# A change to a kernel

A Trainium2 kernel in raw Bass. Each change is traced through the code before it is run; then its result is given, and at the end why.

## The inputs

From the reference program:

~~~python
D_MODEL = 1024
BATCH = 1
SEQ = 1024
DEPTH = 1
D_MIX = D_MODEL
SB_HEAD_DIM = 64
D_SB = D_MIX // 2
SB_HEADS = D_SB // SB_HEAD_DIM
BLOCK_Q = 128
D_LRU = D_MIX // 4
LRU_BLOCKS = 4
LRU_BLOCK = D_LRU // LRU_BLOCKS
LRU_CONV_WIDTH = 4
LRU_C = 8.0
D_CONF = D_MIX // 4
CONF_CONV_WIDTH = 31
D_IN = 3 * D_SB + 2 * D_LRU + 2 * D_CONF
N_GROUPS = 4
EXPERTS_PER_GROUP = 8
N_EXPERTS = N_GROUPS * EXPERTS_PER_GROUP
TOP_K_FINE = 2
D_EXPERT = D_MODEL // 2
MOE_BLOCK = 256
EPS = 1e-6
DEPTH_2 = 2
GRID_W = 64
CTX_LEN = 256
DEEPNORM_ALPHA = (2 * DEPTH_2) ** 0.25
DEEPNORM_BETA = (8 * DEPTH_2) ** -0.25
LN_EPS = 1e-6
N_EVEN = (DEPTH_2 + 1) // 2
N_ODD = DEPTH_2 // 2
GLA_HEADS = 4
GLA_DK = 64
GLA_DV = 128
GLA_QK_W = GLA_HEADS * GLA_DK
GLA_V_W = GLA_HEADS * GLA_DV
GLA_GATE_RANK = 16
GLA_TAU = 16.0
GLA_CHUNK = 64
MLA_HEADS = 8
MLA_NOPE = 64
MLA_ROPE = 32
MLA_V = 64
MLA_Q_RANK = 256
MLA_KV_RANK = 128
MLA_V_W = MLA_HEADS * MLA_V
MLA_SCALE = (MLA_NOPE + MLA_ROPE) ** -0.5
def setup_inputs(seed=0):
    out = dict(first_inputs(seed))
    for name, value in second_inputs(seed + 1).items():
        if name != "x":
            out[name + "_2"] = value
    return out
def setup_inputs(seed=0):
    import zlib
    import numpy as np
    out = dict(_drawn_inputs(seed))
    spreads = {}
    factors = {'k_norm_g': 2.785,
     'lru_ba': 8.0,
     'lru_bx': 6.201,
     'conf_ln_b': 4.255,
     'conf_pw_b': 2.903,
     'ctx_2': 8.0,
     'c_ctx_2': 4.153,
     'ada_b_2': 5.148,
     'gla_b_2': 8.0,
     'gla_norm_g_2': 8.0,
     'mla_q_norm_g_2': 8.0,
     'mla_w_uq_2': 6.905,
     'mla_kv_norm_g_2': 8.0,
     'sgu_b_2': 4.841}
    for name, (base, spread) in spreads.items():
        noise = np.random.default_rng([zlib.crc32(name.encode()), seed]).standard_normal(out[name].shape)
        drawn = base * np.exp(spread * noise) if base else spread * noise
        out[name] = jnp.asarray(drawn.astype(out[name].dtype))
    for name, factor in factors.items():
        out[name] = (out[name] * factor).astype(out[name].dtype)
    return out
~~~

## The kernel

This version passes the check below. Parts that the changes do not touch are left out, as marked.

~~~python
from contextlib import ExitStack
import concourse.bass as bass
from concourse import mybir
F32 = mybir.dt.float32
F32R = mybir.dt.float32r
I32 = mybir.dt.int32
U32 = mybir.dt.uint32
ALU = mybir.AluOpType
ACT = mybir.ActivationFunctionType
AX = mybir.AxisListType.X
ADD, SUB, MUL, MAX, MIN = ALU.add, ALU.subtract, ALU.mult, ALU.max, ALU.min
EPS = 1e-6
class Signal:
    settled = False
    def __init__(self, sem, step):
        self.sem, self.step, self.n, self.count = sem, step, 0, {}
    def up(self, *key):
        self.n += self.step
        assert not Signal.settled or self.count[key] == self.n, (self.sem, key)
        self.count[key] = self.n
        return self.sem, self.step
    def at(self, *key):
        return self.sem, self.count[key] if Signal.settled else self.count.get(key, 0)
class Later:
    def __init__(self, base, stage):
        self.base, self.stage = base, stage
    def up(self, *key):
        return self.base.up(self.stage, *key)
    def at(self, *key):
        return self.base.at(self.stage, *key)
# ... lines 31 to 39 left out
class On:
    def __init__(self, e):
        self.e, self.had = e, {}
    def wait_ge(self, sem, value):
        if value > self.had.get(id(sem), 0):
            self.had[id(sem)] = value
            self.e.wait_ge(sem, value)
# ... lines 47 to 49 left out
class Ring:
    def __init__(self, banks):
        self.banks, self.bank, self.before, self.empty = banks, {}, {}, {}
        self.start()
    def start(self):
        self.at, self.held = {}, {}
    def take(self, key, order):
        n = self.at.get(order, 0)
        self.at[order] = n + 1
        return self.take_bank(key, order[n % len(order)])
    def take_bank(self, key, b):
        self.bank[key] = b
        self.before[key] = self.held.get(b)
        self.held[b] = key
        return self.banks[b]
    def ps(self, *key):
        return self.banks[self.bank[key]]
# ... lines 67 to 70 left out
class Two:
    def __init__(self, hi, lo):
        self.hi, self.lo = hi, lo
T = 1024
NT = 8
D = 1024
CAP = 128
NEXP = 32
# ... lines 79 to 118 left out
def build(nc, A, out):
    constants_at = {}
    at = 0
# ... lines 122 to 128 left out
    with ctx:
        MEM = ctx.enter_context(nc.sbuf_tensor("mem", [128, 401 * K4 // 2], F32))
        mem_at = nc.sbuf_base - 401 * K4 * 2
        CS = ctx.enter_context(nc.sbuf_tensor("cst", [128, NC - 256], F32))
        SM = ctx.enter_context(nc.sbuf_tensor("small", [128, 534], F32))
        PSM = ctx.enter_context(nc.psum_tensor("psm", [128, 8, 512], F32))
        PB = Ring([PSM[:, i, :] for i in range(8)])
        banks = PB.banks
        sigs = []
        def sig(name, step=1):
            sigs.append(Signal(ctx.enter_context(nc.semaphore(name)), step))
            return sigs[-1]
        def load(name):
            return sig(name, 16)
        def mem(kb, shape, p=128):
# ... lines 144 to 154 left out
        def rounded(kb, n):
            if (kb, n) not in rounds:
                rounds[kb, n] = nc.alloc_sbuf_tensor_at(f"r{len(rounds)}", [128, n], F32R,
                                                        offset=mem_at + round(kb * 1024))[:, :]
            return rounds[kb, n]
        def cst(name):
            o, n = constants_at[name]
            return CS[:, o:o + n]
# ... lines 163 to 170 left out
        def mm3(p, o, l, r, c, ls, rs, first, last):
            mm(p, o, l.hi[c][:, ls], r.hi[c][:, rs], first, False)
            mm(p, o, l.hi[c][:, ls], r.lo[c][:, rs], False, False)
            return mm(p, o, l.lo[c][:, ls], r.hi[c][:, rs], False, last)
        ALL = (0, 1, 2, 3, 4, 5, 6, 7)
        def take(p, *key, order=ALL):
            ps = PB.take(key, order)
            for count in PB.emptied(*key):
                p.wait_ge(*count)
            return ps
# ... lines 181 to 191 left out
        LN_EXP = "natural_log_exp_and_others"
# ... lines 193 to 195 left out
        X = mem(0, [NT, D])
# ... lines 197 to 199 left out
        class Pieces:
            def __init__(self, name, pieces, loads):
# ... lines 202 to 210 left out
            def rows(self, kb, srcs, R, n):
                w = R // 2 * n
                hi, lo = [], []
# ... lines 214 to 224 left out
            def fetch(self, p, i, *first):
                kb, srcs, R, n = self.pieces[i]
                for count in first:
                    p.wait_ge(*count)
                if self.prior[i] in self.free:
                    p.wait_ge(*self.free[self.prior[i]])
                for j, (src, o, m) in enumerate(srcs):
                    p.e.dma_start(mem(kb + 8, [R, n])[:, :, o:o + m], src).then_inc(*self.loads[kb].up(self.name, i, j))
# ... lines 233 to 237 left out
            def split_scalar(self, p, i):
                kb, _, R, n = self.pieces[i]
                w = R // 2 * n
                p.wait_ge(*self.landed(i))
                for q in range(2):
                    h, _ = self.halves(kb, w, q)
                    p.e.activation(h, mem(kb + 8, [R * n])[:, w * q:w * q + w], ACT.Copy).then_inc(*self.hi_done.up(i, q))
            def split_vector(self, p, i):
                kb, _, R, n = self.pieces[i]
                w = R // 2 * n
                p.wait_ge(*self.landed(i))
                for q in range(2):
                    h, l = self.halves(kb, w, q)
                    p.wait_ge(*self.hi_done.at(i, q))
                    p.e.tensor_tensor(l, mem(kb + 8, [R * n])[:, w * q:w * q + w], h.bitcast(F32), SUB
                                      ).then_inc(*self.lo_done.up(i, q))
        slot_in = {kb: load(f"slot{kb}_in") for kb in (64, 72, 80, 88, 96, 104, 112, 128, 144, 147, 160)}
        def piece(kb, src, col, n=256):
# ... lines 256 to 258 left out
        def joined(a, b):
            return Two(a.hi + b.hi, a.lo + b.lo)
        def proj3(p, key, w, col, src, t0, m=128, n=512, order=ALL):
# ... lines 262 to 271 left out
        def bn_row(p, s, i, src, arrived=None):
            if arrived is not None:
                p.wait_ge(*arrived)
            b = bnb[:, 12 * (i % 2):12 * (i % 2) + 12]
            p.e.bn_stats(b[:, 0:6], src[:, 0:512])
# ... lines 277 to 292 stand in the diff
                        p.wait_ge(*count)
                    bn_row(p, self.dve, i, self.get(i))
                self.mean_square_vector(p, q)
            def mean_square_vector(self, p, q=None):
                a, b = self.part(q)[0], self.part(q)[-1] + 1
# ... lines 298 to 301 left out
            def stats_scalar(self, p, q=None):
                a, b = self.part(q)[0], self.part(q)[-1] + 1
                if not self.center:
                    p.wait_ge(*self.dve.at("ms", q))
                    src = sq8[:, a:b]
                else:
                    p.wait_ge(*self.dve.at("mv", b - 1))
                    src = mvv[:, a:b, 1]
                rsqrt(p, rs8[:, a:b], src, 1, self.act, "rs", q).then_inc(*self.act.up("rs", q))
            def center_vector(self, p, q=None):
                a, b = self.part(q)[0], self.part(q)[-1] + 1
                p.wait_ge(*self.act.at("rs", q))
                p.e.scalar_tensor_tensor(nb8[:, a:b], mvv[:, a:b, 0], -1.0, rs8[:, a:b], MUL, MUL).then_inc(*self.dve.up("nb", q))
            def norm_vector(self, p, q=None):
                if self.center:
# ... lines 317 to 322 stand in the diff
                        o = p.e.tensor_scalar(self.tmp[i], self.get(i), rs8[:, i:i + 1], None, MUL)
                    o.then_inc(*self.dve.up("norm", i))
            def norm_scalar(self, p, q=None):
                if self.center:
# ... lines 327 to 356 stand in the diff
                                   self.act, "mod", q, c)
                        o = p.e.activation(h, src, ACT.Copy)
                    o.then_inc(*self.act.up("hi", q, c))
            def mod_vector(self, p, q, c, m):
                src = PB.ps(self.name, q, c)[:, 0:128 * m]
                p.wait_ge(*self.pe.at(q, c))
                p.e.tensor_scalar(src, src, self.scale[:, c:c + 1], self.shift[:, c:c + 1], MUL, ADD).then_inc(*self.dve.up("mod", q, c))
# ... lines 364 to 372 stand in the diff
                        o = p.e.scalar_tensor_tensor(l, src, self.scale[:, c:c + 1], h.bitcast(F32), MUL, SUB)
                    else:
                        o = p.e.tensor_tensor(l, src, h.bitcast(F32), SUB)
                    o.then_inc(*self.dve.up("lo", q, c))
                    PB.frees((self.name, q, c), self.dve.at("lo", q, c))
        consts_in, columns_in, gates_in, g1_in = load("consts_in"), load("columns_in"), load("gates_in"), load("g1_in")
        x_in = [load(f"x{i}_in") for i in range(NT)]
# ... lines 380 to 722 left out
        AZ = (7,)
# ... lines 724 to 766 left out
                rsqrt(p, CR, PB.ps("cs", half), 256, conf_act, "r", half).then_inc(*conf_act.up("r", half))
# ... lines 768 to 1054 left out
            rsqrt(p, NR[3 * half + t], PB.ps("on", half, t), 128 * (j1 - j0), on_act, half, t).then_inc(*on_act.up("r", half, t))
# ... lines 1056 to 1067 left out
                    p.e.tensor_tensor(YL[j][:, s0], yt(j)[:, s0], YH[j][:, s0].bitcast(F32), SUB).then_inc(*on_dve.up("lo", half, j))
# ... lines 1069 to 1085 left out
        def w_out_vector(p):
# ... lines 1087 to 1089 left out
            for i in range(NT):
                p.wait_ge(*x_in[i].at("again"))
                for q in range(2):
                    s_ = slice(512 * q, 512 * q + 512)
# ... lines 1094 to 1105 left out
        ADA_AT = [(144, 152), (184.5, 104), (64, 72), (80, 88), (160, 168), (112, 120), (184.5, 176), (64, 72), (80, 88), (160, 168), (112, 120),
# ... lines 1107 to 1120 left out
        def ada_fetch(p, i):
# ... lines 1122 to 1127 left out
            for h in range(2):
                dst, n0 = mem(ADA_AT[i][h], [2048]), 2048 * g
# ... lines 1130 to 1168 left out
        h2d = nc.dram_tensor("h2d", [T, D], F32).ap()
        y2d = nc.dram_tensor("y2d", [2 * T, D], F32).ap()
# ... lines 1171 to 1259 left out
        G1, G2 = small(8), small(8)
# ... lines 1261 to 1265 left out
        EI = small(16).bitcast(I32)
# ... lines 1267 to 1273 left out
            p.then(p.e.tensor_tensor(o, o, iota, ADD), rt_dve, "at", *key)
# ... lines 1275 to 1278 left out
            p.then(p.e.tensor_scalar(o, o, 12582912.0, None, ADD), rt_dve, "rounded", *key)
            p.then(p.e.tensor_scalar(o, o, 12582912.0, None, SUB), rt_dve, "whole", *key)
        def router_vector(p):
# ... lines 1282 to 1297 left out
            p.then(e.tensor_tensor(LM, LF, mask, MUL), rt_dve, "kept")
            p.then(e.tensor_tensor(LM, LM, pen, ADD), rt_dve, "group")
# ... lines 1300 to 1331 left out
            p.then(e.tensor_tensor(OV, OV, BO.unsqueeze(1).broadcast_to([128, 8, 32]), MUL), rt_dve, "moved")
# ... lines 1333 to 1335 left out
                p.then(e.tensor_tensor(OV, PO, o, MUL), rt_dve, "of", k)
# ... lines 1337 to 1344 left out
            for i in range(4):
                s_ = slice(4 * i, 4 * i + 4)
# ... lines 1347 to 1388 left out
        def rows_pool(p):
            p.wait_ge(*n2_dve.at("h", 7))
            p.e.memset(XGB[0], 0.0).then_inc(*moe_pool.up(0))
            p.wait_ge(*ada_pe.at(11))
            p.e.memset(XGB[1], 0.0).then_inc(*moe_pool.up(1))
        RING = [96, 64, 80, 112, 128, 144, 160]
        GW, UW, DW = ("exp_w_gate", 8, 512), ("exp_w_up", 8, 512), ("exp_w_down", 4, 1024)
        turns = [(0, GW)]
        for e in range(NEXP):
            turns += [(e, UW), (e + 1, GW), (e, DW)]
        pieces, place = [], {}
        for e, (nm, c, n) in turns:
            if e < NEXP:
                for q in range(2):
                    r = slice(c // 2 * q, c // 2 * q + c // 2)
                    place[nm, e, q] = len(pieces)
# ... lines 1405 to 1418 stand in the diff
        def cols(parts, n):
# ... lines 1420 to 1438 left out
        def scatter(p, n):
            k = n % 2
            p.wait_ge(*rt_dve.at("rows"))
            p.wait_ge(*moe_act.at("y", n, 1))
            p.e.indirect_dma_start(out=y2d, out_offset=bass.IndirectOffsetOnAxis(ap=TROW[:, n:n + 1].bitcast(U32), axis=0),
                                   in_=YBE[k], in_offset=None, bounds_check=2 * T - 1, oob_is_err=False).then_inc(*y_out[k].up(n))
        def experts_pool(p):
# ... lines 1446 to 1451 left out
            for e in range(2, NEXP):
# ... lines 1453 to 1460 stand in the diff
            for e in range(NEXP):
                product_tensor(p, e, 1, (lambda: turn_tensor(p, e + 1)) if e + 1 < NEXP else None)
                if e + 1 < NEXP:
# ... lines 1464 to 1469 stand in the diff
            p.wait_ge(*rows_in[k].at(n))
            for q in range(2):
                ps = take_bank(p, q, "x", n, q)
                for c in range(4):
                    last = p.e.transpose(ps[:, 128 * c:128 * c + 128], XGB[k][:, 4 * q + c::8], cst("ident"))
                last.then_inc(*moe_pe.up("x", n, q))
        def product_tensor(p, n, v, middle):
            hi, lo = cols(XH[n % 2][0:2], 4), cols(XH[n % 2][2:4], 4)
# ... lines 1478 to 1516 left out
        def experts_scalar(p):
# ... lines 1518 to 1523 left out
            for e in range(NEXP):
                product_scalar(p, e, 1, (lambda: turn_scalar(p, e + 1)) if e + 1 < NEXP else None)
# ... lines 1526 to 1532 stand in the diff
                        down_scalar(p, e)
        def turn_scalar(p, n):
            for q in range(2):
                p.wait_ge(*moe_pe.at("x", n, q))
                if n >= 2:
                    p.wait_ge(*moe_pe.at("gu", n - 2, 1, 1))
# ... lines 1539 to 1548 left out
                p.e.activation(SGB[n % 2], PB.ps("gu", n, 0), ACT.Silu).then_inc(*moe_act.up("silu", n))
                PB.frees(("gu", n, 0), moe_act.at("silu", n))
        def turn_hidden_scalar(p, n):
# ... lines 1552 to 1554 left out
            p.e.activation(HH[n % 2][0], PB.ps("h", n), ACT.Copy).then_inc(*moe_act.up("h", n))
        def down_scalar(p, n):
# ... lines 1557 to 1559 left out
            for o in range(2):
                p.wait_ge(*moe_pe.at("y", n, 1, o))
                p.e.activation(YBE[k][:, 512 * o:512 * o + 512], PB.ps("y", n, o), ACT.Copy).then_inc(*moe_act.up("y", n, o))
                PB.frees(("y", n, o), moe_act.at("y", n, o))
        def experts_vector(p):
            p.wait_ge(*ada_out.at(11))
# ... lines 1566 to 1571 stand in the diff
                else:
# ... lines 1573 to 1575 left out
        def turn_vector(p, n):
            for q in range(2):
                l = XH[n % 2][2 + q]
                p.wait_ge(*moe_act.at("x", n, q))
                if n >= 2:
                    p.wait_ge(*moe_pe.at("gu", n - 2, 1, 1))
                p.e.tensor_tensor(l, PB.ps("x", n, q), XH[n % 2][q].bitcast(F32), SUB).then_inc(*moe_dve.up("x", n, q))
                PB.frees(("x", n, q), moe_dve.at("x", n, q))
        def product_vector(p, n, v, middle):
            for q in range(2):
                ahead_vector(p, place[("exp_w_gate", "exp_w_up")[v], n, q])
# ... lines 1587 to 1598 stand in the diff
            if n >= 2:
# ... lines 1600 to 1627 stand in the diff
                    p.wait_ge(*ov_pe.at("y", b - 1, 1))
                expert = p.e.value_load(EI[0:1, b:b + 1], min_val=0, max_val=31)
                for v, (nm, c, n) in enumerate((GW, UW, DW)):
# ... lines 1631 to 1641 stand in the diff
                    overflow_scatter(p, b - 1)
            overflow_scatter(p, NOV - 1)
        def overflow_scatter(p, b):
            k = b % 2
            p.wait_ge(*ov_act.at("y", b))
            p.wait_ge(*ov_dve.at("y", b))
# ... lines 1648 to 1653 stand in the diff
                for q in range(2):
# ... lines 1655 to 1661 stand in the diff
                    p.wait_ge(*ov_dve.at("x", b, 1))
                    if b:
                        p.wait_ge(*(ov_dve.at("hd", b - 1) if v else ov_act.at("silu", b - 1)))
                    for c in range(8):
                        last = mm(p, banks[2 + v][:, :], XTB[k][:, c, :], OVW[v][:, c, :], c == 0, c == 7)
                    last.then_inc(*ov_pe.up("gu", b, v))
                p.wait_ge(*ov_dve.at("hd", b))
                if b:
                    p.wait_ge(*ov_act.at("h", b - 1))
# ... lines 1671 to 1696 left out
        def overflow_vector(p):
            for b in range(NOV):
                k = b % 2
                for q in range(2):
                    p.wait_ge(*ov_pe.at("x", b, q))
                    if b >= 2:
                        p.wait_ge(*ov_pe.at("gu", b - 2, 1))
                    p.e.tensor_copy(XTB[k][:, 4 * q:4 * q + 4, :], banks[q].rearrange("p (a b) -> p a b", a=4)
                                    ).then_inc(*ov_dve.up("x", b, q))
                p.wait_ge(*ov_pe.at("gu", b, 1))
                p.wait_ge(*ov_act.at("silu", b))
                if b >= 2:
                    p.wait_ge(*ov_pe.at("h", b - 2))
                p.e.tensor_tensor(HDB[k], banks[3], SGB[k], MUL).then_inc(*ov_dve.up("hd", b))
                p.wait_ge(*ov_pe.at("y", b, 0))
# ... lines 1712 to 1741 stand in the diff
            for i in range(NT):
                p.wait_ge(*x_in[i].at("kept"))
        gbc, gnc, qnc, kvc = small(4), small(1), small(2), small(1)
        cols_in, mods_in = load("cols2_in"), load("mods_in")
        SH, SCL = {}, {}
# ... lines 1747 to 1754 left out
        CXR = mem(32, [2, 1024])
# ... lines 1756 to 1763 stand in the diff
                     piece(SB, w_e, 0), piece(SA, w_e, 256), piece(SB, w_e, 1056), piece(SA, w_e, 1312)], slot_in)
        def mods_pool(p):
# ... lines 1766 to 1771 left out
            for key, l, r in (("l0", 0, 0), ("c0", 0, 1), ("l1", 1, 0)):
# ... lines 1773 to 1830 stand in the diff
                p.e.tensor_copy(GV[:, i, :], PB.ps("gv", i)).then_inc(*ev_dve.up("gv", i))
# ... lines 1832 to 1838 stand in the diff
        def turned_by(name, j, o):
# ... lines 1840 to 1843 left out
        for n_, key in enumerate(plain):
# ... lines 1845 to 1868 left out
        def by_channels(p, who, name, j, m, ctx_too, beside):
            for src, nrm, t0, o, n in tiles(name, ctx_too):
                ps, dst = PB.ps(name, j, o)[0:m, 0:n], even_dst(name, j, o, n)
                mine = {"gq": "vector", "gg": "scalar"}.get(name) or turned_by(name, j, o)
                if mine == who:
# ... lines 1874 to 1877 left out
                    elif name == "gg":
                        d = p.e.activation(dst, ps, ACT.Silu)
                    elif who == "scalar":
                        d = p.e.activation(dst, ps, ACT.Copy)
                    else:
                        d = p.e.tensor_copy(dst, ps)
# ... lines 1884 to 1909 stand in the diff
            for i in range(2):
                p.wait_ge(*WV.lo_done.at(2 + i, 1))
            for j in range(4):
                for src, nrm, t0, o, n in CH[1:]:
                    p.wait_ge(*nrm.all_there())
                    proj3(p, ("mg", j, o), w, 128 * j, src, t0).then_inc(*ev_pe.up("mg", j, o))
# ... lines 1916 to 1930 left out
            for j in range(4):
                WV.frees(8 + j // 2, by_channels_tensor(p, "gg", j, 8 + j // 2, 128 * (j % 2), 128, False, gla))
# ... lines 1933 to 1945 stand in the diff
                    p.wait_ge(*ev_pe.at("mg", j, o))
# ... lines 1947 to 1980 left out
        for src, gain, nj, chunks in ((CKV.unsqueeze(1), kvc, 1, ((0, 256), (256, 512), (768, 512))), (CQL, qnc, 2, ((0, 512), (512, 512)))):
# ... lines 1982 to 2775 left out
            def __init__(self, name, layer, w_dram, W, at, tmps, tile, arrived, before, parts, x=lambda i: X[:, i, :],
                         loads=((0, 4), (4, 8)), made=((), ())):
                self.parts, self.x, self.loads, self.made = parts, x, loads, made
                self.layer, self.W, self.tmps, self.tile, self.arrived, self.before = layer, W, tmps, tile, arrived, before
                self.wv = A[w_dram][0].rearrange("(j p) n -> p j n", p=128)
                self.G, self.P1, self.P2 = [mem(kb, [1024]) for kb in at]
                self.pe, self.act, self.dve, self.pool = sig(name + "_pe"), sig(name + "_act"), sig(name + "_dve"), sig(name + "_pool")
                self.w_in = [load(name + f"_w{n}_in") for n in range(len(loads))]
                self.rows_in = [load(name + "_gate_in"), load(name + "_ln_g_in"), load(name + "_ln_b_in")]
# ... lines 2785 to 2812 left out
            def split_scalar(self, p):
                self.before(p)
                for j in range(8):
                    if j not in self.made[0]:
                        self.hi_y(p, j)
                for j in range(8):
                    if j not in self.made[1]:
                        self.hi_w(p, j)
            def split_vector(self, p):
                self.before(p)
                for j in range(8):
                    if j not in self.made[0]:
                        self.lo_y(p, j)
                for j in range(8):
                    if j not in self.made[1]:
                        self.lo_w(p, j)
# ... lines 2829 to 2905 left out
        FGT, UT, VT = mem(128, [4, 1024]), mem(144, [4, 1024]), mem(160, [8, 512])
# ... lines 2907 to 2918 left out
        SGX = [mem(176, [512]), mem(178, [512])]
# ... lines 2920 to 3018 left out
        def odd_scalar(p):
# ... lines 3020 to 3038 left out
            for n, (name, j0) in enumerate(CHANNELS):
# ... lines 3040 to 3042 left out
                for j, half in JH:
                    if name != "f":
# ... lines 3045 to 3048 left out
                        dst = UT[:, j0 + j, half_of(half)] if name == "u" else FGT[:, j0 + j, half_of(half)] if name == "fg" else SGX[k % 2]
# ... lines 3050 to 3103 left out
        def odd_vector(p):
# ... lines 3105 to 3115 left out
            for i in range(8):
                p.wait_ge(*od_act.at("v", i))
                for g_ in range(4):
                    n_ = 4 * i + g_
# ... lines 3120 to 3246 left out
        def tensor(e):
# ... lines 3248 to 3253 left out
            norm2_tensor(p)
            router_tensor(p)
# ... lines 3256 to 3261 stand in the diff
            up_tensor(p)
            latent_tensor(p)
# ... lines 3264 to 3266 left out
        def scalar(e):
# ... lines 3268 to 3271 left out
            attention_scalar(p, conf)
            w_out_scalar(p)
# ... lines 3274 to 3280 stand in the diff
            gla_scalar(p)
            up_scalar(p)
            latent_scalar(p)
            post0.split_scalar(p)
# ... lines 3285 to 3287 left out
        def vector(e):
# ... lines 3289 to 3293 left out
            w_out_vector(p)
            norm2_vector(p)
# ... lines 3296 to 3302 stand in the diff
            gla_vector(p)
            up_vector(p)
            latent_vector(p)
            post0.split_vector(p)
# ... lines 3307 to 3309 left out
        def gpsimd(e):
            p = On(e)
            prologue_pool(p)
            attention_pool(p)
            ada_pool(p)
# ... lines 3315 to 3321 stand in the diff
            post0.pool_rows(p)
            post1.pool_rows(p)
        Signal.settled = False
        for engine in (tensor, scalar, vector, gpsimd, sync):
# ... lines 3326 to 3352 left out
~~~

## The check

Each version is built for the chip and then run in the instruction-level simulator with its race detector on. The run must end, and the outputs must be finite and agree with the reference within bounds. A version can fail by a data race, a semaphore race, a deadlock, NaN or inf, wrong values, a read of memory that it has not written, or a refusal by the build. The simulator fills memory that was never written with NaN and refuses most reads of bytes that still belong to an earlier tile. The race detector takes semaphore waits and drains, with what follows from them, as order. Queue order serves between TensorE's matmuls and transposes, except in the row-tile case below; on another engine it does not order a compute instruction's write after an earlier compute instruction's read, whatever the distance. It also counts as data races, when nothing orders them, two engines on one PSUM bank and 32-partition quadrant, reads included; two matmuls from different row tiles of one tiling mode into one bank and quadrant; and two Pool instructions in which different Q7 cores both read or both write the same 16 partitions, the cores being counted from each operand's start partition. A wait on an engine's compute instruction covers its earlier compute instructions. Most reads of SBUF or PSUM bytes last written under another tensor's name are refused, padding included.

## Change 1, to the kernel above

~~~diff
--- before.py
+++ after.py
@@ -277,16 +277,21 @@
             p.then(p.e.bn_stats(b[:, 6:12], src[:, 512:1024]), s, "bn", i)
             p.e.bn_aggr(mvv[:, i, :], b).then_inc(*s.up("mv", i))
         class Turned:
-            def __init__(self, name, n, get, center, dst, scale, shift, at=range(112, 144, 4)):
+            def __init__(self, name, n, get, center, dst, scale, shift, at=range(112, 144, 4), g=4, last=7, mods=1):
+                self.g, self.last, self.mods, self.at = g, last, mods, list(at)
                 self.n, self.get, self.center, self.dst, self.scale, self.shift, self.name = n, get, center, dst, scale, shift, name
                 self.tmp = [mem(at[i], [D]) for i in range(n)]
                 self.pe, self.act, self.dve = sig(name + "_turned"), sig(name + "_act"), sig(name + "_dve")
             def all_there(self):
-                return self.dve.at("lo", (self.n + 3) // 4 - 1, 7)
+                return self.dve.at("lo", (self.n + self.g - 1) // self.g - 1, self.last)
             def half_there(self, q):
                 return self.dve.at("lo", q, 7)
             def part(self, q):
-                return range(self.n) if q is None else range(4 * q, min(4 * q + 4, self.n))
+                return range(self.n) if q is None else range(self.g * q, min(self.g * q + self.g, self.n))
+            def place_free(self, p, i):
+                j = self.at.index(self.at[i])
+                if j < i:
+                    p.wait_ge(*self.pe.at(j // self.g, self.last))
             def stats_vector(self, p, arrived, q=None):
                 for i in self.part(q):
                     for count in arrived(i):
@@ -317,6 +322,7 @@
                     p.wait_ge(*self.dve.at("nb", q))
                 p.wait_ge(*self.act.at("rs", q))
                 for i in self.part(q)[1::2]:
+                    self.place_free(p, i)
                     if self.center:
                         o = p.e.tensor_scalar(self.tmp[i], self.get(i), rs8[:, i:i + 1], nb8[:, i:i + 1], MUL, ADD)
                     else:
@@ -327,30 +333,32 @@
                     p.wait_ge(*self.dve.at("nb", q))
                 p.wait_ge(*self.act.at("rs", q))
                 for i in self.part(q)[0::2]:
+                    self.place_free(p, i)
                     if self.center:
                         o = p.e.activation(self.tmp[i], self.get(i), ACT.Identity, scale=rs8[:, i:i + 1], bias=nb8[:, i:i + 1])
                     else:
                         o = p.e.activation(self.tmp[i], self.get(i), ACT.Copy, scale=rs8[:, i:i + 1])
                     o.then_inc(*self.act.up("norm", i))
             def blocks(self, half=None, cs=range(8)):
-                return [(q, c, min(4, self.n - 4 * q)) for q in range((self.n + 3) // 4) for c in cs if half in (None, q)]
+                return [(q, c, min(self.g, self.n - self.g * q)) for q in range((self.n + self.g - 1) // self.g) for c in cs
+                        if half in (None, q)]
             def turn_tensor(self, p, half=None, cs=range(8), order=ALL):
                 for q, c, m in self.blocks(half, cs):
                     ps = take(p, self.name, q, c, order=order)
                     for j in range(m):
-                        i = 4 * q + j
+                        i = self.g * q + j
                         p.wait_ge(*(self.dve if i % 2 else self.act).at("norm", i))
                         last = p.e.transpose(ps[:, 128 * j:128 * j + 128], self.tmp[i][:, c::8], cst("ident"))
                     last.then_inc(*self.pe.up(q, c))
             def split_scalar(self, p, half=None, cs=range(8)):
                 for q, c, m in self.blocks(half, cs):
-                    s_ = slice(512 * q, 512 * q + 128 * m)
+                    s_ = slice(128 * self.g * q, 128 * self.g * q + 128 * m)
                     src, h = PB.ps(self.name, q, c)[:, 0:128 * m], self.dst.hi[c][:, s_]
                     p.wait_ge(*self.pe.at(q, c))
                     if self.shift is None:
                         o = p.e.activation(h, src, ACT.Copy, scale=self.scale[:, c:c + 1])
                     else:
-                        if c % 2:
+                        if c % 2 and self.mods:
                             p.wait_ge(*self.dve.at("mod", q, c))
                         else:
                             p.then(p.e.activation(src, src, ACT.Identity, scale=self.scale[:, c:c + 1], bias=self.shift[:, c:c + 1]),
@@ -364,9 +372,9 @@
             def split_vector(self, p, half=None, cs=range(8)):
                 p.wait_ge(*self.dve.at("norm", self.part(half)[-1] // 2 * 2 + 1 if self.n > 1 else 0))
                 for q, c, m in self.blocks(half, cs):
-                    s_ = slice(512 * q, 512 * q + 128 * m)
+                    s_ = slice(128 * self.g * q, 128 * self.g * q + 128 * m)
                     src, h, l = PB.ps(self.name, q, c)[:, 0:128 * m], self.dst.hi[c][:, s_], self.dst.lo[c][:, s_]
-                    if self.shift is not None and c % 2:
+                    if self.shift is not None and c % 2 and self.mods:
                         self.mod_vector(p, q, c, m)
                     p.wait_ge(*self.act.at("hi", q, c))
                     if self.shift is None:
@@ -1405,14 +1413,14 @@
                     pieces.append((RING[len(pieces) % len(RING)], [(A[nm][0, e].rearrange("(p c) n -> p c n", c=c)[:, r, :], 0, n)],
                                    c // 2, n))
         WE = Pieces("experts", pieces, slot_in)
-        XGB = [mem(196, [1024]), mem(188, [1024])]
+        XGB = [mem(196, [1024]), mem(192, [1024])]
         XTB = [mem(40, [8, 128]), mem(44, [8, 128])]
         SGB = [mem(48, [512]), mem(50, [512])]
         HDB = [mem(52, [512]), mem(54, [512])]
         HTB = [mem(56, [4, 128]), mem(58, [4, 128])]
-        YBE = [mem(60, [1024]), mem(192, [1024])]
+        YBE = [mem(60, [1024]), mem(184, [1024])]
         XH = [[rounded(o + 2 * q, 512) for q in range(4)] for o in (40, 176)]
-        HH = [[rounded(o + 2 * q, 512) for q in range(2)] for o in (56, 184)]
+        HH = [[rounded(o + 2 * q, 512) for q in range(2)] for o in (56, 188)]
         rows_in = [load("rows0_in"), load("rows1_in")]
         y_out = [load("y0_out"), load("y1_out")]
         moe_pe, moe_act, moe_dve, moe_pool = sig("moe_pe"), sig("moe_act"), sig("moe_dve"), sig("moe_pool")
@@ -1453,8 +1461,12 @@
                 p.wait_ge(*moe_dve.at("hd", e - 2))
                 gather(p, e)
                 scatter(p, e - 2)
-            for e in range(NEXP - 2, NEXP):
-                scatter(p, e)
+            scatter(p, NEXP - 2)
+            p.wait_ge(*moe_pe.at("y", NEXP - 2, 1, 1))
+            moves_pool(p, (2, 3))
+            p.wait_ge(*moe_pe.at("gu", NEXP - 1, 1, 1))
+            moves_pool(p, (4, 5))
+            scatter(p, NEXP - 1)
         def experts_tensor(p):
             turn_tensor(p, 0)
             product_tensor(p, 0, 0, None)
@@ -1464,6 +1476,7 @@
                     product_tensor(p, e + 1, 0, lambda: turn_hidden_tensor(p, e))
                 else:
                     turn_hidden_tensor(p, e)
+                    nC.turn_tensor(p, 0, CTX_ORDER[0:4], order=TURN_BANKS)
                 down_tensor(p, e)
         def turn_tensor(p, n):
             k = n % 2
@@ -1526,7 +1539,10 @@
                 if e + 1 < NEXP:
                     product_scalar(p, e + 1, 0, lambda: turn_hidden_scalar(p, e))
                 else:
+                    context_norm_scalar(p)
                     turn_hidden_scalar(p, e)
+                    WV.split_scalar(p, 1)
+                    nC.split_scalar(p, 0, CTX_ORDER[0:4])
                 for q in range(2):
                     ahead_scalar(p, place["exp_w_down", e, q])
                     if q:
@@ -1566,6 +1582,8 @@
             turn_vector(p, 0)
             product_vector(p, 0, 0, None)
             for e in range(NEXP):
+                if e == NEXP - 6:
+                    context_stats_vector(p)
                 product_vector(p, e, 1, (lambda: turn_vector(p, e + 1)) if e + 1 < NEXP else None)
                 if e + 1 < NEXP:
                     product_vector(p, e + 1, 0, lambda: turn_hidden_vector(p, e))
@@ -1587,12 +1605,16 @@
                 if q == 0 and middle is not None:
                     middle()
             if v == 1:
+                if n == NEXP - 1:
+                    nC.center_vector(p)
                 p.wait_ge(*moe_pe.at("gu", n, 1, 1))
                 p.wait_ge(*moe_act.at("silu", n))
                 if n >= 2:
                     p.wait_ge(*moe_pe.at("h", n - 2))
                 p.e.tensor_tensor(HDB[n % 2], PB.ps("gu", n, 1), SGB[n % 2], MUL).then_inc(*moe_dve.up("hd", n))
                 PB.frees(("gu", n, 1), moe_dve.at("hd", n))
+                if n == NEXP - 1:
+                    nC.norm_vector(p)
         def turn_hidden_vector(p, n):
             h, l = HH[n % 2]
             p.wait_ge(*moe_act.at("h", n))
@@ -1600,28 +1622,27 @@
                 p.wait_ge(*moe_pe.at("y", n - 2, 1, 1))
             p.e.tensor_tensor(l, PB.ps("h", n), h.bitcast(F32), SUB).then_inc(*moe_dve.up("h", n))
             PB.frees(("h", n), moe_dve.at("h", n))
-        ov_pe, ov_act, ov_dve = sig("ov_pe"), sig("ov_act"), sig("ov_dve")
+        ov_pe, ov_act, ov_dve, ov_pool = sig("ov_pe"), sig("ov_act"), sig("ov_dve"), sig("ov_pool")
         ov_rows = [load("ov_rows0_in"), load("ov_rows1_in")]
         ov_w = [load("ov_gate_in"), load("ov_up_in"), load("ov_down_in")]
         ov_y = [load("ov_y0_out"), load("ov_y1_out")]
-        past = sig("past_overflow")
-        OVW = [mem(128, [8, 512]), mem(64, [8, 512]), mem(80, [4, 1024])]
+        OVW = [mem(72, [8, 512]), mem(126, [8, 512]), mem(88, [4, 1024])]
+        XGO = [mem(188, [1024]), mem(142, [1024])]
         def overflow(p, name, body):
             p.wait_ge(*rt_dve.at("ei"))
+            blocks = p.e.value_load(EI[0:1, 15:16], min_val=0, max_val=15)
             p.wait_ge(*moe_pe.at("y", NEXP - 1, 1, 1))
             p.wait_ge(*moe_act.at("y", NEXP - 1, 1))
             for k in range(2):
                 p.wait_ge(*y_out[k].at(NEXP - 2 + k))
             had = dict(p.had)
-            with p.e.If(p.e.value_load(EI[0:1, 15:16], min_val=0, max_val=15) > 0):
+            with p.e.If(blocks > 0):
                 body(p)
                 p.wait_ge(*ov_pe.at("y", NOV - 1, 1))
                 for k in range(2):
                     p.wait_ge(*ov_y[k].at(NOV - 1 - (NOV - 1 - k) % 2))
                 p.e.nop()
             p.had = had
-            p.e.nop().then_inc(*past.up(name))
-            p.wait_ge(past.sem, 5)
         def overflow_sync(p):
             for b in range(NOV):
                 if b:
@@ -1631,11 +1652,14 @@
                     p.e.dma_start(OVW[v], A[nm][0, bass.ds(expert, 1)].rearrange("a (p c) n -> p (a c) n", c=c)
                                   if not isinstance(p.e, Still) else None).then_inc(*ov_w[v].up(b))
         def overflow_pool(p):
+            for k in range(2):
+                p.e.memset(XGO[k], 0.0).then_inc(*ov_pool.up(k))
             for b in range(NOV):
                 k = b % 2
                 if b >= 2:
                     p.wait_ge(*ov_pe.at("x", b - 2, 1))
-                p.e.indirect_dma_start(out=XGB[k], out_offset=None, in_=h2d,
+                p.wait_ge(*ov_pool.at(k))
+                p.e.indirect_dma_start(out=XGO[k], out_offset=None, in_=h2d,
                                        in_offset=bass.IndirectOffsetOnAxis(ap=TAB[:, NEXP + b:NEXP + b + 1].bitcast(U32), axis=0),
                                        bounds_check=T - 1, oob_is_err=False).then_inc(*ov_rows[k].up(b))
                 if b:
@@ -1648,6 +1672,8 @@
             p.e.indirect_dma_start(out=y2d, out_offset=bass.IndirectOffsetOnAxis(ap=TROW[:, NEXP + b:NEXP + b + 1].bitcast(U32), axis=0),
                                    in_=YBE[k], in_offset=None, bounds_check=2 * T - 1, oob_is_err=False).then_inc(*ov_y[k].up(b))
         def overflow_tensor(p):
+            p.wait_ge(*nC.all_there())
+            p.wait_ge(*ev_act.at("gv", 1))
             for b in range(NOV):
                 k = b % 2
                 p.wait_ge(*ov_rows[k].at(b))
@@ -1655,7 +1681,7 @@
                     if b:
                         p.wait_ge(*ov_dve.at("x", b - 1, q))
                     for c in range(4):
-                        last = p.e.transpose(banks[q][:, 128 * c:128 * c + 128], XGB[k][:, 4 * q + c::8], cst("ident"))
+                        last = p.e.transpose(banks[q][:, 128 * c:128 * c + 128], XGO[k][:, 4 * q + c::8], cst("ident"))
                     last.then_inc(*ov_pe.up("x", b, q))
                 for v in range(2):
                     p.wait_ge(*ov_w[v].at(b))
@@ -1712,30 +1738,30 @@
                 if b >= 2:
                     p.wait_ge(*ov_y[k].at(b - 2))
                 p.e.tensor_copy(YBE[k][:, 0:512], banks[5]).then_inc(*ov_dve.up("y", b))
-        CB = [mem(72 + 8 * i, [2, 1024]) for i in range(4)]
-        XC = [X[:, i, :] if i < 4 else mem(160 + 4 * i, [1024]) for i in range(NT)]
-        cb_in = [load(f"cb{i}_in") for i in range(4)]
+        CB = [mem(72 + 8 * i, [2, 1024]) for i in range(3)]
+        XC = [mem(kb, [1024]) for kb in (96, 100, 167, 171, 176, 180, 184, 188)]
+        cb_in = [load(f"cb{i}_in") for i in range(3)]
         x2d = nc.dram_tensor("x2d", [NT, 128, D], F32).ap()
         cb_dve = sig("cb_dve")
         def combine_sync(p):
-            for i in range(NT + 4):
-                if i >= 4:
-                    p.wait_ge(*cb_dve.at(2 * i - 7))
+            for i in range(NT + 3):
+                if i >= 3:
+                    p.wait_ge(*cb_dve.at(2 * i - 5))
                 if i < NT:
-                    p.e.dma_start(CB[i % 4], y2d[256 * i:256 * i + 256, :].rearrange("(p k) d -> p k d", k=2)).then_inc(*cb_in[i % 4].up(i))
-                if i >= 4:
-                    p.e.dma_start(x2d[i - 4], XC[i - 4]).then_inc(*x_in[i - 4].up("kept"))
-        def combine_pool(p):
-            for i in range(4, NT):
+                    p.e.dma_start(CB[i % 3], y2d[256 * i:256 * i + 256, :].rearrange("(p k) d -> p k d", k=2)).then_inc(*cb_in[i % 3].up(i))
+                if i >= 3:
+                    p.e.dma_start(x2d[i - 3], XC[i - 3]).then_inc(*x_in[i - 3].up("kept"))
+        def moves_pool(p, tiles_):
+            for i in tiles_:
                 p.e.tensor_copy(XC[i], X[:, i, :]).then_inc(*moe_pool.up("moved", i))
         def combine_vector(p, i):
             for q in range(2):
                 if q:
                     p.wait_ge(*cb_dve.at(2 * i))
-                elif i >= 4:
+                elif i >= 2:
                     p.wait_ge(*moe_pool.at("moved", i))
-                p.wait_ge(*cb_in[i % 4].at(i))
-                p.e.scalar_tensor_tensor(XC[i], CB[i % 4][:, q, :], (G1, G2)[q][:, i:i + 1], XC[i], MUL, ADD
+                p.wait_ge(*cb_in[i % 3].at(i))
+                p.e.scalar_tensor_tensor(XC[i], CB[i % 3][:, q, :], (G1, G2)[q][:, i:i + 1], XC[i] if q or i >= 2 else X[:, i, :], MUL, ADD
                                          ).then_inc(*cb_dve.up(2 * i + q))
             bn_row(p, nL.dve, i, XC[i], cb_dve.at(2 * i + 1))
         def kept(p):
@@ -1756,8 +1782,8 @@
         ctx_in = load("ctx_in")
         HC = two_rows(64, 192, 256)
         HL = two_rows(32, 0, T)
-        nC = Turned("ctx_norm", 2, lambda i: CXR[:, i, :], True, HC, SCL["c0"], SH["c0"], at=(32, 36))
-        nL = Turned("lat_norm", NT, lambda i: XC[i], True, HL, SCL["l0"], SH["l0"], at=(126, 130, 134, 138, 163, 167, 171, 142))
+        nC = Turned("ctx_norm", 2, lambda i: CXR[:, i, :], True, HC, SCL["c0"], SH["c0"], at=(32, 36), last=3)
+        nL = Turned("lat_norm", NT, lambda i: XC[i], True, HL, SCL["l0"], SH["l0"], at=(126, 142, 130, 163, 134, 142, 138, 163), g=2, mods=0)
         WV = Pieces("even_w", wide(104, 147, w_e, 512) + wide(SA, SB, w_e, 1984) +
                     [piece(147, w_e, 1568),
                      (SA, [(w_e[:, :, 1824:1984], 0, 160), (w_e[:, :, 1024:1056], 160, 32)], 8, 192),
@@ -1773,58 +1799,58 @@
                 p.e.dma_start(SH[key], ada_d[l, r, 0:1024].rearrange("(p c) -> p c", c=8)).then_inc(*mods_in.up(key, 0))
                 p.e.dma_start(SCL[key], ada_d[l, r, 1024:2048].rearrange("(p c) -> p c", c=8)).then_inc(*mods_in.up(key, 1))
         def even_ahead_sync(p):
+            p.wait_ge(*moe_pe.at("y", NEXP - 2, 1, 1))
+            WV.fetch(p, 1)
             p.wait_ge(*moe_pe.at("y", NEXP - 1, 1, 1))
-            for i in range(2):
-                WV.fetch(p, i)
+            WV.fetch(p, 0)
         def even_sync(p):
             combine_sync(p)
-            for i in range(2, len(WV.pieces)):
+            WV.fetch(p, 2)
+            for i in range(2):
+                p.wait_ge(*x_in[i].at("kept"))
+            for i in range(3, len(WV.pieces)):
                 WV.fetch(p, i)
-        def even_ahead_vector(p):
+        CTX_ORDER = (4, 5, 6, 7, 0, 1, 2, 3)
+        def context_stats_vector(p):
             nC.stats_vector(p, lambda i: [ctx_in.at()])
-            nC.center_vector(p)
-            nC.norm_vector(p)
             p.wait_ge(*mods_in.at("l1", 1))
             for key in SCL:
                 p.e.tensor_scalar(SCL[key], SCL[key], 1.0, None, ADD).then_inc(*ev_dve.up("scale", key))
-            for i in range(2):
-                WV.split_vector(p, i)
-        def even_ahead_scalar(p):
+        def context_norm_scalar(p):
+            p.e.preload_act_table_set(LN_EXP)
             nC.stats_scalar(p)
             nC.norm_scalar(p)
-            for i in range(2):
-                WV.split_scalar(p, i)
-        def even_norms_vector(p):
             p.wait_ge(*ev_dve.at("scale", "l1"))
-            nC.split_vector(p)
-            for q in range(2):
-                for i in nL.part(q):
-                    if i == 6:
-                        nL.split_vector(p, 0, range(4, 8))
-                    combine_vector(p, i)
-                nL.center_vector(p, q)
-                nL.norm_vector(p, q)
-                if q:
-                    for i in (2, 4):
-                        values_out(p, i)
-                    nL.split_vector(p, 1)
-                else:
-                    for i in range(4):
-                        p.wait_ge(*x_in[i].at("kept"))
-                    p.wait_ge(*moe_pool.at("moved", 7))
-                    nL.split_vector(p, 0, range(4))
-        def even_norms_scalar(p):
+        def context_vector(p):
             p.wait_ge(*ev_dve.at("scale", "l1"))
-            nC.split_scalar(p)
+            WV.split_vector(p, 1)
+            nC.split_vector(p, 0, CTX_ORDER)
+            WV.split_vector(p, 0)
+        def context_scalar(p):
+            nC.split_scalar(p, 0, CTX_ORDER[4:8])
+            WV.split_scalar(p, 0)
             for i in range(2):
                 values_out(p, i)
-            for q in range(2):
-                nL.stats_scalar(p, q)
-                nL.norm_scalar(p, q)
-                if q:
-                    for i in (3, 5):
+        def even_norms_vector(p):
+            for k in range(4):
+                for n_, i in enumerate(nL.part(k)):
+                    if k:
+                        nL.split_vector(p, k - 1, range(4 * n_, 4 * n_ + 4))
+                    combine_vector(p, i)
+                nL.center_vector(p, k)
+                nL.norm_vector(p, k)
+                p.wait_ge(*moe_pool.at("moved", 7))
+            nL.split_vector(p, 3)
+        def even_norms_scalar(p):
+            p.e.preload_act_table_set(LN_EXP)
+            for k in range(4):
+                nL.stats_scalar(p, k)
+                nL.norm_scalar(p, k)
+                nL.split_scalar(p, k, range(4))
+                if k:
+                    for i in (2 * k, 2 * k + 1):
                         values_out(p, i)
-                nL.split_scalar(p, q)
+                nL.split_scalar(p, k, range(4, 8))
         def values_out(p, i):
             p.wait_ge(*ev_pe.at("gv", i))
             if i in GV_VECTOR:
@@ -1832,7 +1858,7 @@
             else:
                 p.e.activation(GV[:, i, :], PB.ps("gv", i), ACT.Copy).then_inc(*ev_act.up("gv", i))
             PB.frees(("gv", i), (ev_dve if i in GV_VECTOR else ev_act).at("gv", i))
-        GV_VECTOR = (2, 4, 6, 8)
+        GV_VECTOR = ()
         ev_pe, ev_act = sig("ev_pe"), sig("ev_act")
         CH = [(HC, nC, 0, 0, 256), (HL, nL, 0, 256, 512), (HL, nL, 512, 768, 512)]
         turn_by = {}
@@ -1884,26 +1910,29 @@
                     d.then_inc(*s.up(name, j, o))
                     PB.frees((name, j, o), s.at(name, j, o))
                 run(beside)
-        def values_by_chunks(p, tiles_, w, nrm, half):
-            nrm.turn_tensor(p, half, range(4), order=TURN_BANKS)
-            for c in range(8):
-                p.wait_ge(*nrm.dve.at("lo", half, c))
+        def values_by_chunks(p, tiles_, w, nrm, group, order, then=None):
+            for n_, c in enumerate(order):
+                if n_ == 7 and then is not None:
+                    nL.turn_tensor(p, then, range(4), order=TURN_BANKS)
+                if n_ % 4 == 0:
+                    p.wait_ge(*WV.lo_done.at(c // 4, 1))
+                p.wait_ge(*nrm.dve.at("lo", group, c))
                 for i in tiles_:
                     src, t0 = (HC, 128 * i) if i < 2 else (HL, 128 * (i - 2))
-                    ps = PB.ps("gv", i) if c else take(p, "gv", i, order=VALUE_BANKS)
-                    last = mm3(p, ps[:, :], src, w, c, slice(t0, t0 + 128), slice(0, 512), c == 0, c == 7)
-                    if c == 7:
+                    ps = PB.ps("gv", i) if n_ else take(p, "gv", i, order=VALUE_BANKS)
+                    last = mm3(p, ps[:, :], src, w, c, slice(t0, t0 + 128), slice(0, 512), n_ == 0, n_ == 7)
+                    if n_ == 7:
                         last.then_inc(*ev_pe.up("gv", i))
-                if c < 4:
-                    nrm.turn_tensor(p, half, range(c + 4, c + 5), order=TURN_BANKS)
+                if n_ < 4:
+                    nrm.turn_tensor(p, group, order[n_ + 4:n_ + 5], order=TURN_BANKS)
         TURN_BANKS, VALUE_BANKS = (0, 1, 2, 3), (4, 5, 6, 7)
+        def context_tensor(p):
+            values_by_chunks(p, range(2), joined(WV.two[0], WV.two[1]), nC, 0, CTX_ORDER)
         def even_tensor(p, norms):
             w = joined(WV.two[0], WV.two[1])
-            for i in range(2):
-                p.wait_ge(*WV.lo_done.at(i, 1))
-            values_by_chunks(p, range(2), w, nC, 0)
-            values_by_chunks(p, range(2, 6), w, nL, 0)
-            values_by_chunks(p, range(6, 10), w, nL, 1)
+            nL.turn_tensor(p, 0, range(4), order=TURN_BANKS)
+            for k in range(4):
+                values_by_chunks(p, range(2 + 2 * k, 4 + 2 * k), w, nL, k, range(8), k + 1 if k < 3 else None)
             for i in range(2):
                 WV.frees(i, ev_pe.at("gv", 9))
             w = joined(WV.two[2], WV.two[3])
@@ -1933,13 +1962,11 @@
         def even_elementwise(p, who, split, norms, gla):
             s = ev_act if who == "scalar" else ev_dve
             split(p, 2)
-            for i in range(6, 10):
-                if (who == "vector") == (i in GV_VECTOR):
+            split(p, 3)
+            if who == "scalar":
+                for i in (8, 9):
                     values_out(p, i)
-                if i == 7:
-                    split(p, 3)
-            if who == "scalar":
-                kept(p)
+            kept(p)
             for i in range(8):
                 if who == "scalar":
                     j, o = i // 2, (256, 768)[i % 2]
@@ -3256,6 +3283,7 @@
             ada_tensor(p, 9, 12)
             table_tensor(p)
             experts_tensor(p)
+            context_tensor(p)
             overflow(p, "tensor", overflow_tensor)
             even_tensor(p, latents_tensor(p))
             gla_tensor(p)
@@ -3274,7 +3302,7 @@
             norm2_scalar(p)
             router_scalar(p)
             experts_scalar(p)
-            even_ahead_scalar(p)
+            context_scalar(p)
             overflow(p, "scalar", overflow_scalar)
             even_norms_scalar(p)
             even_scalar(p, latents_scalar(p))
@@ -3296,7 +3324,7 @@
             router_vector(p)
             table_vector(p)
             experts_vector(p)
-            even_ahead_vector(p)
+            context_vector(p)
             overflow(p, "vector", overflow_vector)
             even_norms_vector(p)
             even_vector(p, latents_vector(p))
@@ -3315,7 +3343,7 @@
             rows_pool(p)
             experts_pool(p)
             overflow(p, "gpsimd", overflow_pool)
-            combine_pool(p)
+            moves_pool(p, (6, 7))
             gla_pool(p)
             up_pool_copies(p)
             latent_pool(p)
~~~

### Trace

1. The diff in order.
- `Turned`: group size `g`, last block `last`, switch `mods`, and `place_free` for shared `tmp` places.
- Expert buffers: XGB[1] at 192, YBE[1] at 184, HH[1] at 188 (KiB).
- `experts_pool`: after `scatter(30)`, `moves_pool` (2, 3) behind `moe_pe` ("y", 30, 1, 1), then (4, 5) behind ("gu", 31, 1, 1).
- `experts_tensor`, `experts_scalar`, `experts_vector`: context norm, `WV.split_scalar(p, 1)` and context splits move into the expert tail.
- Overflow: `past` removed, OVW at 72, 126 and 88, new XGO at 188 and 142.
- Combine: three CB at 72, 80 and 88; XC at 96, 100, 167, 171, 176, 180, 184, 188.
- `nC` has last=3; `nL` has g=2 and tmp at 126, 142, 130, 163, 134, 142, 138, 163.
- `even_ahead_sync`: `WV.fetch(p, 1)` behind "y" of expert 30, fetch 0 behind "y" of expert 31.
- Value tiles, norms and tensor order regrouped; all values leave through ScalarE; the top-level calls follow.

2. `Turned` arithmetic. For `nL`, n=8 and g=2 give q=0..3, slices of 256 columns and m=2; `all_there` is ("lo", 3, 7). For `nC`, g=4 and n=2 give q=0 with m=2, and the order 4,5,6,7,0,1,2,3 ends at c=3, matching last=3. Counts agree.

3. Are the shared `nL` places reused too early? i=5 has place 142, index 1, so `place_free` waits for `pe.at(0, 7)`. i=7 has place 163, index 3, and waits for `pe.at(1, 7)`. Each is the last transpose of the group that reads the place. For `nC`, at=(32, 36) gives j=i and no wait. Closed by `if j < i`.

4. Does X survive until it is read? Combine 0 and 1 read `X[:, i, :]` on VectorE in its first group; tiles 2..7 are copied by Pool. `nL.split_vector(p, 0, ...)` runs only after `p.wait_ge(*moe_pool.at("moved", 7))`. ScalarE's c=0..3 results and the layout of `two_rows` rest on left-out lines. The turns of c=4..7 follow `nrm.dve.at("lo", group, c)`, so they also follow the moved wait.

5. Removal of `past`. Each engine waits before the If for y of expert 31 and for both y_out, and inside the body for the last `ov_pe` y and both `ov_y`. Later reuse of 72..104 and 126..146 therefore follows the body when it is taken. XGO[0] at 188..192 covers HH[1], whose last reader is y of expert 31, which is waited for. XGO is cleared by memset, and the gather waits for `ov_pool`. No fault shows here.

6. CB count. Three buffers: tile i=3 is fetched after `cb_dve.at(1)`, the second combine of tile 0; i=10 waits for `cb_dve.at(15)`. The keys match 2i-5, and the store of XC[i-3] follows the same wait.

7. What do the expert slots hold at the tail? `turns` has 97 entries and (32, GW) is skipped, so 96 entries of two pieces give 192. The final indices are GW31 = 184, 185; DW30 = 186, 187; UW31 = 188, 189; DW31 = 190, 191. RING is [96, 64, 80, 112, 128, 144, 160]. 184 % 7 = 2 gives slot 80; 185 gives 112; 186 gives 128; 187 gives 144; 188 % 7 = 6 gives 160; 189 % 7 = 0 gives 96; 190 gives 64; 191 gives 80.

8. Size of a slot. UW has c=8, so R=4 and n=512: 2048 floats, 8 KiB raw at kb+8. The hi and lo halves total 16 KiB. UW31 q=0 therefore fills 160..176. The body of `halves` is left out, but hi plus lo of 2048 values needs 16 KiB, and the RING spacing is 16.

9. When is UW31 read? `experts_tensor` at e=30 issues product(30, 1), product(31, 0) and down(30). At e=31 it issues product(31, 1), which reads piece 188. So the matmuls over slot 160 come after ("y", 30, 1, 1) on TensorE, and ("gu", 31, 1, 1) is signalled only after them.

10. Pool move. The lines are `p.wait_ge(*moe_pe.at("y", NEXP - 2, 1, 1))` then `moves_pool(p, (2, 3))`. XC[2] = 167..171 and XC[3] = 171..175, both inside 160..176. Does some earlier Pool wait cover product(31, 1)? Before it stands `scatter(p, 30)`, which waits for `moe_act.at("y", 30, 1)`. ScalarE evacuates y of expert 30 after down(30), and this does not require gu(31, 1). The wait for ("gu", 31, 1, 1) comes only after these copies. So the Pool writes of 167..175 are unordered with TensorE's reads of UW31, and with its splits unless those happen to be earlier.

11. Does the hardware order these anyway? The Trainium skill's architecture overview says engines run their own streams and synchronize only through semaphores. The copies and the matmuls sit on different engines, so nothing closes it.

12. The same question for sync: `WV.fetch(p, 1)` after y of expert 30. The piece at 147 lands at 155..163. Slot 144 (DW30 q=1) is free by then, but 160..163 belongs to piece 188. `fetch` waits only for `self.free[self.prior[i]]` of its own `Pieces`, and no `first` count is passed. The DMA write of 160..163 is likewise unordered with gu(31, 1). The exact placing within `wide` is left out, though `slot_in` lists 147.

13. Does the neighbour (4, 5) behave? XC[4], XC[5] = 176..184 cover XH[1], last read by gu(31, 1), and ("gu", 31, 1, 1) precedes them. That one closes, which sets off the missing order for (2, 3).

14. Weighing. The norm places, CB counts and overflow waits hold on the printed lines. The Pool copies into 167..175, backed by the early DMA into 155..163, meet the last expert's up weights with no wait between. The damage to values may also be real, but the race detector should report the overlap first. The forecast is a data race in SBUF.

Verdict before the run: it fails with a data race (chance of passing: 12 in 100).

### Result

The version failed with a data race.

~~~text
RaceCondition: Single-core race (core 0)
WRITE(mem) without proper synchronization with prior op READ(r53_102) which is DVE instruction #993, but this WRITE is only synchronized with DVE instructions through #992. The current op is SDMA packets on HWDGE queue of SP (qSPDynamicHW) engines 0,1,2,3,4,5,6,7,8,9,10,11,12,13,14,15 (#266 on engine 0).
Prior Instruction I-17471 : DVE TensorTensor wait:S[experts_hi]>=377 out=[dt.float32r@r63_112_set:[[1024, 128], [1, 1024]]] in=[dt.float32@mem_set+43008:[[51328, 128], [1, 1024]], dt.float32@r53_102_set:[[1024, 128], [1, 1024]]] op=AluOpType.subtract  update:S[experts_lo]++1
Current Instruction I-20887 :  SP DMACopy wait:S[moe_pe]>=345 out=[dt.float32@mem_set+39680:[[51328, 128], [512, 4], [1, 512]]] in=[dt.float32@in_even_w_in_2_dram_set+10496:[[19968, 128], [2496, 4], [1, 512]]] queue=qSPDynamicHW mode=Copy oob_is_err=True cce_op=AluOpType.bypass single_packet=False ant_dge_precooked=True  update:S[slot147_in]+=16
~~~

## Trying a fix

Step 12 found it: the write at `mem` +39680 is 155 KiB, behind `moe_pe` 345; `experts_hi` 377 marks piece 188's split. It and step 10's copies need ("gu", 31, 1, 1). Likely the same slip: `HC.hi` rows 4..7 written over DW31's slot 64 before y 31.

~~~diff
--- before.py
+++ after.py
@@ -1463,8 +1463,6 @@
                 scatter(p, e - 2)
             scatter(p, NEXP - 2)
-            p.wait_ge(*moe_pe.at("y", NEXP - 2, 1, 1))
-            moves_pool(p, (2, 3))
             p.wait_ge(*moe_pe.at("gu", NEXP - 1, 1, 1))
-            moves_pool(p, (4, 5))
+            moves_pool(p, (2, 3, 4, 5))
             scatter(p, NEXP - 1)
         def experts_tensor(p):
@@ -1543,5 +1541,4 @@
                     turn_hidden_scalar(p, e)
                     WV.split_scalar(p, 1)
-                    nC.split_scalar(p, 0, CTX_ORDER[0:4])
                 for q in range(2):
                     ahead_scalar(p, place["exp_w_down", e, q])
@@ -1800,5 +1797,5 @@
                 p.e.dma_start(SCL[key], ada_d[l, r, 1024:2048].rearrange("(p c) -> p c", c=8)).then_inc(*mods_in.up(key, 1))
         def even_ahead_sync(p):
-            p.wait_ge(*moe_pe.at("y", NEXP - 2, 1, 1))
+            p.wait_ge(*moe_pe.at("gu", NEXP - 1, 1, 1))
             WV.fetch(p, 1)
             p.wait_ge(*moe_pe.at("y", NEXP - 1, 1, 1))
@@ -1828,5 +1825,5 @@
             WV.split_vector(p, 0)
         def context_scalar(p):
-            nC.split_scalar(p, 0, CTX_ORDER[4:8])
+            nC.split_scalar(p, 0, CTX_ORDER)
             WV.split_scalar(p, 0)
             for i in range(2):
~~~

("gu", 31, 1, 1) follows both down(30) and the reads of slot 160, whose splits it waited for, so fetch 1 and Pool tiles 2 and 3 are ordered. The context high halves now follow `down_scalar` of expert 31, hence its reads of slot 64. The new risk is a deadlock if the left-out down banks include 0..3, held by the context turns; a hidden race in the regrouped norms is the other. A pass is somewhat likelier than not. Chance of passing: 62 in 100.

The patched version passed the check.

The pass shows that the patched order holds in the simulator; it was not run on a chip. The patch cures the reported race. Its wait also covers the second half of UW31, which neither move touches. Fetch 1 and the two Pool copies now wait for the up product of expert 31, and four context splits follow its down product. Those splits were moved on a guess at `two_rows`, whose lines are left out, so nothing printed shows that they had to move; neither that hunk nor the Pool hunk was tested alone.

## Why change 1 failed

The message itself gives the rule: a write needs a synchronized order after the earlier read. Before the change both fetches waited for y of expert 31, and the Pool copies and context splits came after the overflow step, behind that same wait. `fetch` consults its own `Pieces` object, which does not know the expert slot. A chip could be harmed too: by the architecture page of the Trainium skill, engines synchronize through semaphores alone, so the DMA could overwrite high weights before VectorE or TensorE reads them.

The trace in hindsight. The forecast was right, and step 12 decided it. It named the matmuls as the readers, while the message names VectorE's subtract of the same piece; step 10 had mentioned the splits for the Pool copies. Its placement leaned on left-out `wide`; the offset and `slot147_in` settle it.

Step 14 led with the Pool copies. That second fault stands in the printed lines, but no message reports it; the patched version orders those copies too. Steps 4 and 8 rested on left-out lines, `two_rows` and `halves`. The trace did not ask whether the context splits on ScalarE, moved before `down_scalar` of expert 31, write into DW31's slot at 64; the try did, and no run reported it.

To carry over. When a prefetch, copy or split is moved ahead into the tail of a slot ring, compute its full byte range, list every slot of the other ring that it touches, and check that it is ordered after the last read and the last write of those bytes, splits included.
